# A change to a kernel

A Trainium2 kernel in raw Bass. Each change is traced through the code before it is run; then its result is given, and at the end why.

## The inputs

From the reference program:

~~~python
D_MODEL = 2048
BATCH = 1
SEQ = 512
DEPTH = 1
MEM_LEN = 256
A_HEADS = 6
A_HEAD_DIM = 128
A_KV_RANK = 256
IDX_HEADS = 16
IDX_DIM = 64
TOPK_MAX = 256
Q_BLOCK = 128
B_HEADS = 12
B_KV_HEADS = 2
B_HEAD_DIM = 64
WINDOW = 128
BAND_BLOCK = 128
C_HEADS = 4
C_HEAD_DIM = 128
NUM_BUCKETS = 32
MAX_DISTANCE = 128
EPS = 1e-6
A_WIDTH = A_HEADS * A_HEAD_DIM
B_WIDTH = B_HEADS * B_HEAD_DIM
B_KV_WIDTH = B_KV_HEADS * B_HEAD_DIM
C_WIDTH = C_HEADS * C_HEAD_DIM
N_BRANCH = 3
IN_SIZES = (A_WIDTH, A_KV_RANK, IDX_HEADS * IDX_DIM, IDX_DIM, IDX_HEADS, A_WIDTH,
            B_WIDTH, B_KV_WIDTH, B_KV_WIDTH, B_WIDTH,
            C_WIDTH, C_WIDTH,
            N_BRANCH * D_MODEL)
IN_COLS = sum(IN_SIZES)
HEAD_DIM = 64
MIX_WIDTH = D_MODEL
N_HEADS_A = (MIX_WIDTH // 2) // HEAD_DIM
N_HEADS_B = (MIX_WIDTH // 2) // HEAD_DIM
WIDTH_A = N_HEADS_A * HEAD_DIM
WIDTH_B = N_HEADS_B * HEAD_DIM
IN_WIDTH = 4 * WIDTH_A + 4 * WIDTH_B
T5_MAX_DISTANCE = 1024
GRID_W = 64
NA_ROWS = 8
def setup_inputs(seed=0):
    out = dict(first_inputs(seed))
    for name, value in second_inputs(seed + 1).items():
        if name != "x":
            out[name + "_2"] = value
    return out
def setup_inputs(seed=0):
    import zlib
    import numpy as np
    out = dict(_drawn_inputs(seed))
    spreads = {}
    factors = {'norm_g': 4.299,
     'kv_norm_g': 8.0,
     'idx_k_ln_g': 7.492,
     'idx_k_ln_b': 8.0,
     'q_norm_a': 8.0,
     'k_norm_a': 8.0,
     'q_norm_b': 8.0,
     'k_norm_b': 8.0,
     'sinks_b': 27.52,
     'mem_norm_g': 8.0,
     'q_norm_c': 8.0,
     'k_norm_c': 8.0,
     'gate_bias': 8.0,
     't5_bias_2': 7.757,
     'na_rpb_2': 6.154,
     'ln_bias_2': 2.842}
    for name, (base, spread) in spreads.items():
        noise = np.random.default_rng([zlib.crc32(name.encode()), seed]).standard_normal(out[name].shape)
        drawn = base * np.exp(spread * noise) if base else spread * noise
        out[name] = __import__('jax').numpy.asarray(drawn.astype(out[name].dtype))
    for name, factor in factors.items():
        out[name] = (out[name] * factor).astype(out[name].dtype)
    return out
~~~

## The kernel

This version passes the check below. Parts that the changes do not touch are left out, as marked.

~~~python
from contextlib import ExitStack
import numpy as np
import concourse.bass as bass
from concourse import mybir
F32 = mybir.dt.float32
F32R = mybir.dt.float32r
ACT = mybir.ActivationFunctionType
ALU = mybir.AluOpType
AX = mybir.AxisListType
P = 128
D, T, MEM = 2048, 512, 256
KT = D // P
# ... lines 13 to 28 left out
G_UP, G_WO, G_IN2, G_OUT2 = 52, 60, 68, 100
# ... lines 30 to 94 left out
def build_kernel(nc, wst, xt_in, mem_in, par_in, con_in, pos_in, tab1_in, tab2_in, rpb_in, lng_in, lnb_in, out):
# ... lines 96 to 113 left out
    with ctx:
# ... lines 115 to 322 left out
        def split_hi(act, c, s, early=False):
            act.wait_ge(w_loaded[s], 8 * (c - s) - 16)
            act.wait_ge(chunk_used, c - 3 if early else c - 1)
            act.activation(w_hi[s][:], w_raw[s][:], ACT.Copy).then_inc(hi_ready, 1)
        def split_lo(dve, c, s):
            dve.wait_ge(hi_ready, c + 1)
            dve.tensor_tensor(w_lo[s][:], w_raw[s][:], w_hi[s][:].bitcast(F32), ALU.subtract).then_inc(lo_ready, 1)
# ... lines 330 to 380 left out
        PARTS_1 = ((0, 3), (3, 6), (6, 10), (10, 14), (14, 15), (15, 16))
        PARTS_2 = ((0, 4), (4, 8), (14, 15), (8, 10), (10, 14), (15, 16))
# ... lines 383 to 416 left out
        def _(sp):
# ... lines 418 to 458 left out
            with sp.Fori(G_IQ, G_OUT2 + 1) as g:
# ... lines 460 to 465 left out
            def load_y(n):
                k0, k1 = PARTS_2[Y_LOADS[n]]
                sp.dma_start(o_raw[:, k0:k1, :], y_d[k0:k1].rearrange("n p t -> p n t")).then_inc(y_loaded[n], 16)
            sp.wait_ge(chunk_used, 2 * G_OUT2 - 1)
# ... lines 470 to 473 left out
            last_weights(2 * G_OUT2 + 2)
            sp.wait_ge(chunk_used, 2 * G_OUT2)
# ... lines 476 to 479 left out
            for c in range(2 * G_OUT2 + 3, 2 * N_GROUPS):
# ... lines 481 to 494 left out
        def _(pe):
# ... lines 496 to 797 left out
            def up_group(j, first=False):
                for s in range(2):
                    chunk_ready(pe, 2 * j + (2 * G_UP + s))
                    for kt in range(CK):
                        k = CK * s + kt
                        if first:
                            parts_split(pe, k, PARTS_1, 0)
# ... lines 805 to 930 left out
            def y_split(pe, k):
                for n, (k0, k1) in enumerate(PARTS_2):
                    if k == k0:
                        pe.wait_ge(oh_s, len(PARTS_1) + n + 1)
                        pe.wait_ge(olo_s, len(PARTS_1) + n + 1)
# ... lines 936 to 947 left out
            def early_products(c, kts):
                if 0 in kts:
                    chunk_ready(pe, 2 * G_OUT2 + c)
# ... lines 951 to 967 left out
            def out_group(n_out, s):
# ... lines 969 to 979 left out
                for c in range(4):
# ... lines 981 to 990 left out
                    if not early:
                        chunk_ready(pe, 2 * G_OUT2 + 4 * n_out + c)
# ... lines 993 to 997 left out
            for b in range(TB):
# ... lines 999 to 1004 left out
                for c in range(4):
                    if b == 0:
                        chunk_ready(pe, 2 * G_OUT2 + 12 + c)
# ... lines 1008 to 1015 left out
        def _(act):
# ... lines 1017 to 1079 left out
            split_hi(act, 8, 0, early=True)
            act.wait_ge(rs_s, 3)
            act.activation(ssk[:, 8:16], ssk[:, 0:8], ACT.Sqrt).then_inc(rt_s, 1)
            split_hi(act, 9, 1, early=True)
# ... lines 1084 to 1087 left out
            for c in (9, 10, 11):
                if c > 9:
                    split_hi(act, c, c % 2)
                for i in range(4 * (c - 8), 4 * (c - 8) + 4):
                    tr_hi(i)
            split_hi(act, 12, 0)
            act.wait_ge(w_loaded[1], 16 * 5)
            copy(ik_hi_w[:], w_raw[1][:]).then_inc(hi_ready, 1)
            def hi2(g):
                split_hi(act, 2 * g + 1, 1)
                split_hi(act, 2 * g + 2, 0)
# ... lines 1099 to 1111 left out
            split_hi(act, 14, 0)
# ... lines 1113 to 1128 left out
            split_hi(act, 2 * G_IQ, 0)
            kv_out(1)
            split_hi(act, 2 * G_IQ + 1, 1)
# ... lines 1132 to 1137 left out
            split_hi(act, 2 * G_IQ + 2, 0)
            root(4, 24)
            split_hi(act, 2 * G_IQ + 3, 1)
            iq_out(G_IQ, 0)
            split_hi(act, 2 * G_IQ + 4, 0)
            root(5, 8)
            split_hi(act, 2 * G_IQ + 5, 1)
            iq_out(G_IQ + 1, 1)
            split_hi(act, 2 * G_IQ + 6, 0)
            split_hi(act, 2 * G_IQ + 7, 1)
            iq_out(G_IQ + 2, 0)
            split_hi(act, 2 * G_IQ + 8, 0)
# ... lines 1150 to 1182 left out
            def idx_act(i, last=False):
                for par in range(2):
                    g, t = 2 * i + (G_MIX + par), 2 * i + par
                    for e in range(2):
# ... lines 1187 to 1192 left out
                        split_hi(act, 2 * g + (1 + e), 1 - e)
# ... lines 1194 to 1234 left out
            def mix_item(kind, it0, i, par, last=False):
                it = 2 * i + (it0 + par)
                g = 2 * i + (G_MIX + 6 + it0 + par)
                for hs in range(4):
                    if hs == 0:
                        split_hi(act, 2 * g + 1, 1)
                    att_act(kind, it, hs, params[:, bass.ds(4 * i + (PAR["sink"][0] + 2 * par), 2)] if kind == "B" else None, last)
                    if hs == 2:
                        split_hi(act, 2 * g + 2, 0)
                if last:
                    act.wait_ge(o_ready, 18)
                    for p in range(2):
                        part_hi(PARTS_1, p, 1)
                mix_out(g, i, par, 6 + it0)
            for kind, it0, n in (("B", 2, ITEMS_B), ("C", 8, ITEMS_C), ("A", 12, ITEMS_A)):
                with act.Fori(0, n // 2 - (kind == "A")) as i:
                    for par in range(2):
                        mix_item(kind, it0, i, par)
            for par in range(2):
                mix_item("A", 12, ITEMS_A // 2 - 1, par, last=(par == 1))
            for p in range(2, 4):
                part_hi(PARTS_1, p, 1)
            split_hi(act, 2 * G_UP + 1, 1)
            for p in range(4, 6):
                part_hi(PARTS_1, p, 1)
            def up_hi_out(j):
                act.wait_ge(up_ch, 5 * j + 5)
                copy(act_a[0][:, bass.ds(2 * j, 2), :], m_acc[:], scale=0.5).then_inc(up_hi, 1)
            split_hi(act, 2 * G_UP + 2, 0)
            up_hi_out(0)
            with act.Fori(1, 8) as j:
                hi2(j + G_UP)
                up_hi_out(j)
            with act.Fori(0, 4) as i:
                for s in range(2):
                    g = 2 * i + (G_WO + s)
                    hi2(g)
                    act.wait_ge(x1f_s, 4 * i + (2 * s + 6))
                    copy(act_b[0][:, bass.ds(4 * i + 2 * s, 2), :], stage[s][:]).then_inc(x1h_s, 1)
            def exp2(kind, step, cc):
                u, w = unit_of(step, cc), 512 if kind == "A2" else 256
                slot, off = at2(kind, cc)
                for e in range(2):
                    pr = prob[:, 2 * slot + e, off:off + w]
                    act.wait_ge(m2_ready, 2 * u + (e + 1))
                    act.activation(pr, pr, ACT.Exp, bias=nmx[:, cc, e:e + 1], accum_out=rs[:, cc, e:e + 1]).then_inc(e2_ready, 1)
            def last_hi(k, par):
                act.wait_ge(o2_ready, k + 1)
                copy(act_b[0][:, k, :], o_st[par][:]).then_inc(oh_s, 1)
            def y_hi(p):
                k0, k1 = PARTS_2[p]
                act.wait_ge(y_loaded[Y_LOADS.index(p)], 32)
                copy(act_b[0][:, k0:k1, :], o_raw[:, k0:k1, :]).then_inc(oh_s, 1)
            def pair_step(step, par, kind, before, new, final=False):
                for cc in range(4):
                    g = 2 * step + (G_IN2 + cc // 2)
                    if kind:
                        split_hi(act, 2 * g + (cc % 2 + 1), 1 - cc % 2)
                        if cc % 2 == 0:
                            for c in (cc, cc + 1):
                                exp2(kind, step, c)
                    if new:
                        if not kind:
                            split_hi(act, 2 * g + (cc % 2 + 1), 1 - cc % 2)
                        if cc == 1:
                            summed(g)
                            dst, src = q_rows(new, qkvg[1 - par][0][:], bank[0][:])
                            copy(dst, src)
                            dst, src = q_rows(new, q_raw[new == "N2"][:], bank[0][:])
                            copy(dst, src).then_inc(ev_act, 1)
                        elif cc == 3:
                            if final:
                                for p in range(2):
                                    y_hi(p)
                            summed(g)
                            if not (isinstance(step, int) and step == 0):
                                act.wait_ge(ev_dve, evac_dve(step - 1, 1))
                            act.activation(th_2[:, par, :], bank[in2_banks(kind, cc)[1]][:], ACT.Tanh, scale=0.5).then_inc(ev_act, 1)
            pair_step(0, 1, None, None, "A2")
            pair_step(1, 0, "A2", None, "A2")
            with act.Fori(0, 3) as i:
                pair_step(2 * i + 2, 1, "A2", "A2", "A2")
                pair_step(2 * i + 3, 0, "A2", "A2", "A2")
            pair_step(8, 1, "A2", "A2", "N2")
            pair_step(9, 0, "M2", "A2", "N2")
            with act.Fori(0, 2) as i:
                pair_step(2 * i + 10, 1, "M2", "M2", "N2")
                pair_step(2 * i + 11, 0, "M2", "M2", "N2")
            pair_step(14, 1, "M2", "M2", "N2")
            pair_step(15, 0, "M2", "M2", "N2", final=True)
            split_hi(act, 2 * G_OUT2 + 1, 1)
            for c in range(4):
                exp2("M2", 16, c)
            last_hi(14, 0)
# ... lines 1329 to 1334 stand in the diff
                act.wait_ge(w_loaded[c % 2], 8 * (2 * G_OUT2 + c - c % 2) - 16)
                act.wait_ge(chunk_used, 2 * G_OUT2 + (12 if c == 15 else 11))
                act.activation(last_hi_w[c - 12][:], w_raw[c % 2][:], ACT.Copy).then_inc(hi_ready, 1)
            def rows_out(n_out):
                for c in range(1 if n_out else 3, 5):
# ... lines 1340 to 1346 stand in the diff
                        last_split_hi(c)
                act.wait_ge(chunk_used, 2 * G_OUT2 + 4 * n_out + 4)
                for b in range(2):
                    last = copy(z[:, b, 512 * n_out:512 * n_out + 512], bank[4 * (n_out % 2) + b][:])
                last.then_inc(ev_act, 1)
            for n_out in range(3):
                rows_out(n_out)
            for b in range(TB):
                act.wait_ge(ln_e, b + 1)
                act.activation(ssk[:, b:b + 1], rsk[:, b:b + 1], ACT.Sqrt).then_inc(rt2_s, 1)
        @block.vector
        def _(dve):
            for first, n in ((l_ready, 8), (m_ready, 8), (p_ready, 8), (pt_dve, 4), (o_ready, 2), (i_acc, 6),
                             (up_ev, 3), (up_lo, 1), (x1f_s, 4), (ev_dve, 4)):
                dve.sem_inc(first, n)
            def scaled(dst, src, by):
                return dve.tensor_scalar(dst, src, by, None, ALU.mult)
            dve.wait_ge(par_s, 16)
            def mem_lo(m, halves=(0, 1)):
                for n in halves:
                    dve.wait_ge(mh_s, 2 * m + n + 1)
                    dve.scalar_tensor_tensor(out=mem_t[1][:, 2 * m + n, :], in0=mem_raw[:, m, n * MEM:(n + 1) * MEM],
                                             scalar=pcol("mem_g", 2 * m + n), in1=mem_t[0][:, 2 * m + n, :].bitcast(F32),
                                             op0=ALU.mult, op1=ALU.subtract).then_inc(ml_s, 1)
            def first_split_lo(c, kt):
                cols = slice(512 * kt, 512 * kt + 512)
                dve.wait_ge(first_hi if kt < 3 else hi_ready, 3 * c + kt + 1 if kt < 3 else c + 1)
                dve.tensor_tensor(lo_m[c][:, cols], raw_m[c][:, cols], hi_m[c][:, cols].bitcast(F32), ALU.subtract)\
                    .then_inc(first_lo if kt < 3 else lo_ready, 1)
            def mem_out(kv):
                dve.wait_ge(chunk_used, 4 * kv + 4)
                dve.wait_ge(rs_s, 2)
                scaled((mem_kn, mem_vn)[kv][:, 0, :], bank[2 * kv][:], rstd[:, 0:1]).then_inc(ev_dve, 1)
            def rows_copied(jobs):
                for n in jobs:
                    _, _, a, b, dst = BIAS_JOBS[n]
                    dve.wait_ge(pb_s, n - n % 2 + 2)
                    dve.tensor_copy(dst, bank[n % 4][0:dst.shape[0], 0:b - a]).then_inc(pe_s, 1)
            def tr_scale(i):
                dve.wait_ge(rbc_s, 1)
                if i >= 2:
                    dve.wait_ge(tt_s, i - 1)
                    dve.wait_ge(tl_s, i - 1)
                dve.scalar_tensor_tensor(out=tr_h[i % 2][:], in0=x_raw[:, i, :], scalar=pcol("norm_g", i),
                                         in1=rbc[:], op0=ALU.mult, op1=ALU.mult).then_inc(th_s, 1)
            def tr_lo(i):
                dve.wait_ge(tt_s, i + 1)
                dve.tensor_tensor(act_a[1][:, i, :], tr_h[i % 2][:], act_a[0][:, i, :].bitcast(F32), ALU.subtract)\
                    .then_inc(tl_s, 1)
            for c in range(4):
                for kt in range(4):
                    mem_lo(2 * c + kt // 2, (kt % 2,))
                    first_split_lo(c, kt)
            def mem_split_lo(c):
                dve.wait_ge(hi_ready, c + 1)
                dve.tensor_tensor(lo_m[c % 4][:], raw_m[c % 4][:], hi_m[c % 4][:].bitcast(F32), ALU.subtract).then_inc(lo_ready, 1)
            mem_split_lo(4)
            mem_split_lo(5)
            dve.wait_ge(sq_used, 4)
            dve.tensor_copy(row_sums[0][:], bank[6][:, 0:256]).then_inc(rows_s, 1)
            mem_split_lo(6)
            dve.wait_ge(stm_s, 1)
            dve.tensor_scalar(ssq[:, 0:4], bank[5][:, 0:4], 1.0 / D, EPS, ALU.mult, ALU.add).then_inc(rs_s, 1)
            mem_split_lo(7)
            dve.wait_ge(rt_s, 1)
            dve.reciprocal(rstd[:, 0:4], ssq[:, 4:8]).then_inc(rs_s, 1)
            mem_out(0)
            dve.wait_ge(sq_used, 12)
            dve.tensor_copy(row_sums[1][:], bank[7][:, 0:256]).then_inc(rows_s, 1)
            dve.wait_ge(stx_s, 1)
            dve.tensor_scalar(ssk[:, 0:8], bank[5][:, 8:16], 1.0 / D, EPS, ALU.mult, ALU.add).then_inc(rs_s, 1)
            dve.wait_ge(rt_s, 2)
            dve.reciprocal(rsk[:, 0:8], ssk[:, 8:16]).then_inc(rs_s, 1)
            dve.wait_ge(rs_s, 4)
            for b in range(TB):
                last = scaled(rdiag[:, b, :], ident, rsk[:, 2 * b:2 * b + 1])
            last.then_inc(rd_s, 1)
            split_lo(dve, 8, 0)
            dve.wait_ge(rb_s, 1)
            dve.tensor_copy(rbc[:], bank[7][:]).then_inc(rbc_s, 1)
            tr_scale(0)
            for i in range(KT):
# ... lines 1429 to 1433 left out
                if i == 1:
                    split_lo(dve, 9, 1)
                if i == 2:
                    mem_out(1)
                if i in (6, 10):
                    split_lo(dve, 9 + i // 4, (9 + i // 4) % 2)
# ... lines 1440 to 1446 left out
            split_lo(dve, 12, 0)
# ... lines 1448 to 1454 left out
            def lo2(g):
                split_lo(dve, 2 * g + 1, 1)
                split_lo(dve, 2 * g + 2, 0)
# ... lines 1458 to 1484 left out
            split_lo(dve, 14, 0)
            dve.wait_ge(sp_h, 1)
            dve.tensor_tensor(ckv_t[1][:], ckv_f[:], ckv_t[0][:].bitcast(F32), ALU.subtract).then_inc(sp_l, 1)
            split_lo(dve, 15, 1)
# ... lines 1489 to 1513 left out
            split_lo(dve, 2 * G_IQ, 0)
            kv_out(1, range(1, TB))
            split_lo(dve, 2 * G_IQ + 1, 1)
# ... lines 1517 to 1543 left out
            split_lo(dve, 2 * G_IQ + 2, 0)
            key_sums(range(TB))
            means(24, P)
            split_lo(dve, 2 * G_IQ + 3, 1)
# ... lines 1548 to 1556 left out
            split_lo(dve, 2 * G_IQ + 4, 0)
# ... lines 1558 to 1564 left out
            split_lo(dve, 2 * G_IQ + 5, 1)
# ... lines 1566 to 1572 left out
            split_lo(dve, 2 * G_IQ + 6, 0)
            keys_out((0, 1))
            split_lo(dve, 2 * G_IQ + 7, 1)
            iq_out(G_IQ + 2, 0)
            split_lo(dve, 2 * G_IQ + 8, 0)
# ... lines 1578 to 1600 left out
            for s in range(2):
                split_lo(dve, 2 * (G_Q + s) + 1, 1)
                if s == 0:
                    mem_keys_out()
                split_lo(dve, 2 * (G_Q + s) + 2, 0)
# ... lines 1606 to 1637 left out
            def idx_dve(i, last=False):
                for par in range(2):
                    g, t = 2 * i + (G_MIX + par), 2 * i + par
                    for e in range(2):
# ... lines 1642 to 1649 left out
                        split_lo(dve, 2 * g + (1 + e), 1 - e)
# ... lines 1651 to 1734 left out
            def mix_item(kind, it0, i, par, last=False):
# ... lines 1736 to 1744 left out
                for hs in range(4):
                    att_dve(kind, it, hs, lambda: split_lo(dve, 2 * g + 1, 1), last, **kw)
                    if hs == 2:
                        split_lo(dve, 2 * g + 2, 0)
# ... lines 1749 to 1778 left out
            def part_lo(parts, p, before):
                k0, k1 = parts[p]
                dve.wait_ge(oh_s, before + p + 1)
                dve.tensor_tensor(act_b[1][:, k0:k1, :], o_raw[:, k0:k1, :], act_b[0][:, k0:k1, :].bitcast(F32),
                                  ALU.subtract).then_inc(olo_s, 1)
            for p in range(4):
                part_lo(PARTS_1, p, 0)
            split_lo(dve, 2 * G_UP + 1, 1)
            for p in range(4, 6):
                part_lo(PARTS_1, p, 0)
            def up_out(j):
# ... lines 1790 to 1795 left out
                if not (isinstance(j, int) and j == 0):
                    split_lo(dve, 2 * g + 1, 1)
# ... lines 1798 to 1801 left out
                split_lo(dve, 2 * g + 2, 0)
# ... lines 1803 to 1887 left out
                        last = dve.scalar_tensor_tensor(
                            out=ov, in0=bank[O_BANK][:, P * cb:P * cb + P].rearrange("p (r c) -> p r c", c=16),
                            scalar=0.5, in1=gv, op0=ALU.mult, op1=ALU.mult)
                last.then_inc(o2_ready, 1)
            def last_lo(k, par, n):
                dve.wait_ge(oh_s, len(PARTS_1) + n)
                dve.tensor_tensor(act_b[1][:, k, :], o_st[par][:], act_b[0][:, k, :].bitcast(F32), ALU.subtract)\
                    .then_inc(olo_s, 1)
            def beat_dve(kind, before, step, cc, par, split):
                if cc % 2 == 0:
                    if cc == 0 and kind == "A2":
                        dve.wait_ge(b2_loaded[par], bias2_count(step, par))
                    elif cc == 0:
                        dve.wait_ge(nb_ready, 2 * step - 16)
                    for c in (cc, cc + 1):
                        soft2_a(kind, step, c, par)
                    split()
                    for c in (cc, cc + 1):
                        soft2_b(kind, step, c)
                        if kind == "A2" or c % 2:
                            flip2(kind, step, c)
                else:
                    if before == ("A2" if cc == 1 else "M2"):
                        gated2(before, step - 1, 1 - par)
                    split()
            def pair_step(step, par, kind, before, new, final=False):
                for cc in range(4):
                    g = 2 * step + (G_IN2 + cc // 2)
                    split = lambda: split_lo(dve, 2 * g + (cc % 2 + 1), 1 - cc % 2)
                    if kind:
                        beat_dve(kind, before, step, cc, par, split)
                    if new:
                        if not kind:
                            split()
                        if cc == 1:
                            summed(g)
                            q_l, k_l = qk_lo(new, 1 - par)
                            q_h, k_h = qkvg[1 - par][0:2]
                            if new == "A2" and isinstance(step, int) and step == 0:
                                for s in range(2):
                                    dve.wait_ge(x1_out[s], 80)
                            dve.tensor_scalar(k_h[:], bank[1][:], HD2 ** -0.5, None, ALU.mult).then_inc(x1h_s, 1)
                            dve.wait_ge(x1h_s, step + 11)
                            dve.scalar_tensor_tensor(out=k_l[:], in0=bank[1][:], scalar=HD2 ** -0.5, in1=k_h[:].bitcast(F32),
                                                     op0=ALU.mult, op1=ALU.subtract).then_inc(ev_dve, 1)
                            dve.wait_ge(ev_act, evac_act(step, 0))
                            dve.tensor_tensor(q_l[:], q_raw[new == "N2"][:], q_h[:].bitcast(F32), ALU.subtract)\
                                .then_inc(x1l_s, 1)
                        elif cc == 3:
                            if final:
                                part_lo(PARTS_2, 0, len(PARTS_1))
                            summed(g)
                            if not (isinstance(step, int) and step < 2):
                                dve.wait_ge(v2_stored, 64 * step - 64)
                                dve.nop(nofuse=True)
                            dst, src = qkvg[1 - par][2][:], bank[in2_banks(kind, cc)[0]][:]
                            if new == "N2":
                                dst, src = dst.rearrange("p (w r c) -> p w r c", w=2, r=8), src.rearrange("p (r w c) -> p w r c", w=2, r=8)
                            dve.transpose(dst, src)
                            dve.wait_ge(ev_act, evac_act(step, 1))
                            if kind == "M2":
                                dve.wait_ge(o2_ready, step - 1)
                            dve.scalar_tensor_tensor(out=qkvg[1 - par][3][:], in0=th_2[:, par, :], scalar=1.0,
                                                     in1=bank[in2_banks(kind, cc)[1]][:], op0=ALU.add,
                                                     op1=ALU.mult).then_inc(ev_dve, 1)
            pair_step(0, 1, None, None, "A2")
            pair_step(1, 0, "A2", None, "A2")
            with dve.Fori(0, 3) as i:
                pair_step(2 * i + 2, 1, "A2", "A2", "A2")
                pair_step(2 * i + 3, 0, "A2", "A2", "A2")
            pair_step(8, 1, "A2", "A2", "N2")
            pair_step(9, 0, "M2", "A2", "N2")
            with dve.Fori(0, 2) as i:
                pair_step(2 * i + 10, 1, "M2", "M2", "N2")
                pair_step(2 * i + 11, 0, "M2", "M2", "N2")
            pair_step(14, 1, "M2", "M2", "N2")
            pair_step(15, 0, "M2", "M2", "N2", final=True)
            dve.wait_ge(nb_ready, 16)
            for cc in range(2):
                soft2_a("M2", 16, cc, 1)
# ... lines 1968 to 1983 stand in the diff
            def last_split_lo(c):
                dve.wait_ge(hi_ready, 2 * G_OUT2 + c + 1)
# ... lines 1986 to 1992 stand in the diff
                    for c in range(13, 16):
                        last_split_lo(c)
                dve.wait_ge(chunk_used, 2 * G_OUT2 + 4 * n_out + 4)
                cols = slice(512 * n_out, 512 * n_out + 512)
                for b in range(2, TB):
                    last = dve.tensor_copy(z[:, b, cols], bank[4 * (n_out % 2) + b][:])
                last.then_inc(ev_dve, 1)
                dve.wait_ge(ev_dve, EV_DVE_OUT + n_out + 1)
                dve.wait_ge(ev_act, EV_ACT_OUT + n_out + 1)
                for b in range(TB):
                    last = dve.bn_stats(st_z[:, b, 6 * n_out:6 * n_out + 6], z[:, b, cols])
                last.then_inc(st_s, 1)
            for n_out in range(3):
                rows_out(n_out)
            dve.wait_ge(ln_loaded, 32)
            for b in range(TB):
                dve.wait_ge(blk_done, b + 1)
                dve.bn_stats(st_z[:, b, 18:24], bank[4 + b][:]).then_inc(st_s, 1)
                dve.wait_ge(st_s, b + 4)
                dve.bn_aggr(mv[:, b, :], st_z[:, b, :]).then_inc(ln_s, 1)
                dve.wait_ge(ln_s, 2 * b + 1)
                dve.tensor_scalar(rsk[:, b:b + 1], mv[:, b, 1:2], LN_EPS, None, ALU.add).then_inc(ln_e, 1)
                dve.scalar_tensor_tensor(out=z[:, b, 0:1536], in0=z[:, b, 0:1536], scalar=mv[:, b, 0:1],
                                         in1=ln_g[:, 0:1536], op0=ALU.subtract, op1=ALU.mult)
                dve.scalar_tensor_tensor(out=z[:, b, 1536:2048], in0=bank[4 + b][:], scalar=mv[:, b, 0:1],
                                         in1=ln_g[:, 1536:2048], op0=ALU.subtract, op1=ALU.mult).then_inc(ln_m, 1)
                dve.wait_ge(rt2_s, b + 6)
                dve.reciprocal(rsk[:, b:b + 1], ssk[:, b:b + 1]).then_inc(ln_s, 1)
                dve.wait_ge(ln_s, 2 * b + 2)
                dve.wait_ge(ln_m, b + 1)
                for c0, c1 in OUT_PIECES[b]:
                    dve.scalar_tensor_tensor(out=z[:, b, c0:c1], in0=z[:, b, c0:c1], scalar=rsk[:, b:b + 1],
                                             in1=ln_b[:, c0:c1], op0=ALU.mult, op1=ALU.add).then_inc(ln_v, 1)
        @block.gpsimd
        def _(pool):
            pool.memset(warm[:], 0.0).then_inc(warm_s, 1)
            pool.wait_ge(ev_act, 5)
            pool.wait_ge(ev_dve, 6)
            for h in range(HEADS_C):
                pool.dma_start(v_d[6 + h, :, 0:256].rearrange("p (b c) -> p b c", c=P),
                               mem_vn[:, :, h * P:(h + 1) * P]).then_inc(kst_v, 16)
            for n, done in enumerate(staged_out + o_out + x1_out + y_out):
                pool.dma_start(first_d[n:n + 1, :], con_in[n:n + 1, 0:16]).then_inc(done, 16)
            def bias_rows(dst, src):
                pool.dma_start(dst.ap(), src.unsqueeze(1).to_broadcast(list(dst.shape))).then_inc(brow_out, 16)
            pool.wait_ge(ev_dve, 7)
            for j in range(ITEMS_B):
                pool.dma_start(v_d[j].rearrange("p (b c) -> p b c", c=P),
                               bkv_n[:, :, 64 + 64 * (j // 3):192 + 64 * (j // 3)]).then_inc(kst_v, 16)
            pool.wait_ge(kv_act, 8)
            pool.wait_ge(kv_dve, 8)
            for h in range(HEADS_A):
                pool.dma_start(v_d[10 + h].rearrange("p (b c) -> p b c", c=P),
                               v_nat[:, :, h * P:(h + 1) * P]).then_inc(kst_v, 16)
            def tiles(dst, i):
                return dst[bass.ds(i, 2)].rearrange("n p t -> p n t")
            def iq_store(g):
                pool.wait_ge(ev_act, g)
                pool.wait_ge(ev_dve, g)
                pool.dma_start(iq_d[2 * (g - G_IQ):2 * (g - G_IQ) + 2].rearrange("n p t -> p n t"), stage[g % 2][:])\
                    .then_inc(staged_out[g % 2], 16)
            pool.wait_ge(pe_s, 6)
            iq_store(G_IQ)
            bias_rows(rows_a, rows_1a[:])
            pool.wait_ge(sp_o, 3)
            for j in range(ITEMS_B):
                pool.dma_start(k_d[j], kt_b[:, j // 3, :]).then_inc(kst_k, 16)
            iq_store(G_IQ + 1)
            bias_rows(rows_b, rows_1b[:])
            iq_store(G_IQ + 2)
            bias_rows(rows_2d, rows_2[:])
            pool.wait_ge(sp_o, 7)
            for h in range(HEADS_A):
                pool.dma_start(k_d[10 + h], kt_a[:, h, :]).then_inc(kst_k, 16)
            iq_store(G_IQ + 3)
            bias_rows(rows_n, rpb_in.rearrange("h r c -> h (r c)"))
            pool.wait_ge(sp_o, 8)
            for h in range(HEADS_C):
                pool.dma_start(k_d[6 + h, :, 0:256], kt_c[:, h, :]).then_inc(kst_k, 16)
            pool.wait_ge(kst_v, 256)
# ... lines 2073 to 2162 left out
            for p in range(4):
                load_part(o_d, PARTS_1, p)
# ... lines 2165 to 2167 left out
            load_part(o_d, PARTS_1, 4)
            pool.wait_ge(o_out[1], 144)
            load_part(o_d, PARTS_1, 5)
# ... lines 2171 to 2300 left out
            for n_out in range(2, 4):
                pool.wait_ge(chunk_used, 2 * G_OUT2 + 4 * n_out - 4)
# ... lines 2303 to 2354 left out
~~~

## The check

Each version is built for the chip and then run in the instruction-level simulator with its race detector on. The run must end, and the outputs must be finite and agree with the reference within bounds. A version can fail by a data race, a semaphore race, a deadlock, NaN or inf, wrong values, a read of memory that it has not written, or a refusal by the build. The simulator fills memory that was never written with NaN and refuses most reads of bytes that still belong to an earlier tile.

## Change 1, to the kernel above

~~~diff
--- before.py
+++ after.py
@@ -1329,6 +1329,7 @@
             y_hi(3)
             y_hi(4)
             split_hi(act, 2 * G_OUT2 + 2, 0)
+            split_hi(act, 2 * G_OUT2 + 3, 1)
             last_hi(15, 1)
             act.drain().then_inc(barrier, 1)
             def last_split_hi(c):
@@ -1340,7 +1341,7 @@
                     if c == 3:
                         act.wait_ge(xr_loaded[(n_out + 1) % 2], 16 * ((n_out + 1) // 2) + 80)
                         copy(xw[(n_out + 1) % 2][:], xw[(n_out + 1) % 2][:], scale=ALPHA).then_inc(x1_scaled, 1)
-                    if 4 * n_out + c < 13:
+                    if 4 * n_out + c < 13 and n_out + c > 3:
                         split_hi(act, 2 * G_OUT2 + 4 * n_out + c, c % 2)
                 if n_out == 2:
                     for c in range(13, 16):
@@ -1968,16 +1969,17 @@
             split_lo(dve, 2 * G_OUT2 + 1, 1)
             for cc in range(2, 4):
                 soft2_a("M2", 16, cc, 1)
+            part_lo(PARTS_2, 1, len(PARTS_1))
             for cc in range(4):
                 soft2_b("M2", 16, cc)
                 if cc % 2:
                     flip2("M2", 16, cc)
-            part_lo(PARTS_2, 1, len(PARTS_1))
             gated2("M2", 15, 0)
             last_lo(14, 0, 3)
             part_lo(PARTS_2, 3, len(PARTS_1))
             part_lo(PARTS_2, 4, len(PARTS_1))
             split_lo(dve, 2 * G_OUT2 + 2, 0)
+            split_lo(dve, 2 * G_OUT2 + 3, 1)
             gated2("M2", 16, 1)
             last_lo(15, 1, 6)
             dve.drain().then_inc(barrier, 1)
@@ -1986,7 +1988,7 @@
                 dve.tensor_tensor(last_lo_w[c - 12][:], w_raw[c % 2][:], last_hi_w[c - 12][:].bitcast(F32),
                                   ALU.subtract).then_inc(lo_ready, 1)
             def rows_out(n_out):
-                for c in range(1 if n_out else 3, 5):
+                for c in range(1 if n_out else 4, 5):
                     if 4 * n_out + c < 13:
                         split_lo(dve, 2 * G_OUT2 + 4 * n_out + c, c % 2)
                 if n_out == 2:
~~~

### Trace

1. The hunks in order.
- ACT, before `last_hi(15, 1)`: adds `split_hi(act, 2 * G_OUT2 + 3, 1)`, touching `w_raw[1]`, `w_hi[1]`, `hi_ready`, and waits on `w_loaded[1]` and `chunk_used`.
- ACT `rows_out`: the guard of `split_hi` gains `and n_out + c > 3`.
- DVE: `part_lo(PARTS_2, 1, len(PARTS_1))` moves ahead of the `soft2_b`/`flip2` loop, touching `act_b[1][:, 4:8]`, `o_raw`, `oh_s`, `olo_s`.
- DVE, before `gated2("M2", 16, 1)`: adds `split_lo(dve, 2 * G_OUT2 + 3, 1)`, touching `w_lo[1]`, `hi_ready`, `lo_ready`.
- DVE `rows_out`: the range for `n_out == 0` starts at 4 instead of 3.

2. The added ACT split. With G_OUT2 = 100 it is chunk 203. It waits for `w_loaded[1]` at 8 * 202 - 16 = 1600 and `chunk_used` at 202, then raises `hi_ready` to 204. Does it wait on work that itself needs `last_hi(15, 1)`? A `chunk_used` of 202 means chunks up to 201 are consumed. If an output chunk holds four k tiles, as four chunks per `n_out` over 16 tiles suggest, chunk 201 needs tiles 4 to 7, which is PARTS_2 part 1. `y_split` at k = 4 asks for `oh_s` and `olo_s` of 6 + 1 + 1 = 8. `y_hi(1)` and the moved `part_lo` supply them earlier in their queues. PE's order in `early_products` and SP's loads around lines 476 to 494 are left out, so this cannot be closed fully; no printed line shows a cycle.

3. The moved `part_lo`. It waits `oh_s >= 6 + 1 + 1 = 8`, which ACT reaches with `y_hi(0)` and `y_hi(1)` inside `pair_step(15, ..., final=True)`. It reads `o_raw[:, 4:8]` and `act_b[0][:, 4:8]`, both ready once `oh_s` is 8. Was `act_b[1][:, 4:8]` free? The y loads behind that count are issued after `sp.wait_ge(chunk_used, 2 * G_OUT2 - 1)`, and the tile range matches the one ACT overwrites in `act_b[0]` under the same order. The order of `olo_s` increments is unchanged: part 0, part 1, tile 14, parts 3 and 4, tile 15. No fault found here.

4. The added DVE split. `dve.wait_ge(hi_ready, c + 1)` is 204, met by step 2's increment. It writes `w_lo[1]` after ACT has seen `chunk_used` 202, so the former chunk 201 is consumed. `lo_ready` still goes up in chunk order: 202, then 203, then 204 from `rows_out(0)` with c = 4.

5. The ACT guard, by hand. Is chunk 203 the only one it drops?
- n_out = 0: c = 3 gives 3 > 3, false, so 203 is skipped as intended. c = 4 gives 4 > 3, so 204 is split and `hi_ready` becomes 205.
- n_out = 1: c = 1 gives 2, false, so chunk 205 is skipped. c = 2 gives 3, false, so 206 is skipped. c = 3 gives 4, so 207 is split. c = 4 gives 208.
- n_out = 2: c = 1 gives 3, false, so 209 is skipped. c = 2 splits 210, c = 3 splits 211 and c = 4 splits 212.

The new term adds `n_out + c`, not `4 * n_out + c`. Chunks 205, 206 and 209 lose their high halves on ACT.

6. The DVE side, by hand. Its guard is still `4 * n_out + c < 13`, and for n_out = 1 the range is 1 to 4. `split_lo(dve, 205, 1)` therefore waits for `hi_ready >= 206`. ACT left it at 205.

7. Can ACT supply the 206th count from a later chunk? ACT in `rows_out(1)` passes c = 1 and c = 2 with nothing issued, waits `xr_loaded`, scales `xw`, and enters `split_hi(act, 207, 1)`. That needs `act.wait_ge(chunk_used, c - 1)`, 206, meaning chunk 205 is consumed. PE consumes it behind `chunk_ready(pe, 2 * G_OUT2 + 4 * n_out + c)`, whose body is left out; its name and the two split counters indicate the halves of chunk 205. Those come only from `split_hi`/`split_lo` of 205: the first is never issued, and the second stands at `hi_ready` 206.

The cycle is ACT waiting for PE on chunk 205, PE waiting for DVE's `lo_ready` (and `hi_ready`), and DVE waiting for ACT's `hi_ready`. ACT executes its queue in order (the Trainium skill's PSUM page calls ScalarE and VectorE queues strict FIFO), so no later increment can pass the blocked one.

8. Ranking. Output group 0 can finish: 200 to 203 are split, and 204 is ready for group 1. The stall then comes at chunk 205 on every schedule, before any output row is finished. Steps 2 to 4 show no printed fault that would be met earlier. The wrong guard makes three engines wait for ever, so a hang is the forecast.

Verdict before the run: it deadlocks (chance of passing: 2 in 100).

### Result

The version deadlocked.

~~~text
DeadlockException: Deadlock detected!
simulate(): machine quiescent with 11 timeline(s) still parked — deadlock:
  Core 0: ACT waits for SP, SP waits for DVE, DVE waits for ACT.
  The program has branches, so an instruction said to be still to come may never run.
  Core 0: ACT is stuck at I-10584 (EventSemaphore, just before kernel.py:326): w_loaded1 (Sem101) is 1616 and must be >= 1632. SP I-319 (DMACopy, kernel.py:465) would add 16, but SP is stuck at it; 4 more instructions would add to it.
  Core 0: SP is stuck at I-319 (DMACopy, kernel.py:465): lo_ready (Sem105) is 205 and must be >= 206. DVE I-14165 (TensorTensor, kernel.py:329) would add 1, but DVE is stuck at it; 10 more instructions would add to it.
  Core 0: DVE is stuck at I-14165 (TensorTensor, kernel.py:329): hi_ready (Sem104) is 205 and must be >= 206. ACT I-10585 (Activation, kernel.py:326) would add 1, but comes 1 instruction after I-10584, where ACT is stuck; 7 more instructions would add to it.
  Core 0: PL is stuck at I-15469 (EventSemaphore, just bef
~~~

## Trying a fix

Step 5 found it: the guard drops chunks 205, 206 and 209. DVE's 206 against `hi_ready` 205 is chunk 205. ACT's 1632 is chunk 207; SP, waiting for `lo_ready` 206, replaces step 7's PE link. The PL line is cut.

~~~diff
--- before.py
+++ after.py
@@ -1342,5 +1342,5 @@
                         act.wait_ge(xr_loaded[(n_out + 1) % 2], 16 * ((n_out + 1) // 2) + 80)
                         copy(xw[(n_out + 1) % 2][:], xw[(n_out + 1) % 2][:], scale=ALPHA).then_inc(x1_scaled, 1)
-                    if 4 * n_out + c < 13 and n_out + c > 3:
+                    if 3 < 4 * n_out + c < 13:
                         split_hi(act, 2 * G_OUT2 + 4 * n_out + c, c % 2)
                 if n_out == 2:
~~~

The guard now skips only chunk 203, already split before `last_hi(15, 1)`, and issues 204 to 212 once each, matching DVE's `split_lo` calls. `hi_ready` then reaches 206 after chunk 205. The failed run had already passed both added splits and the barrier. Left-out waits in the later output groups could still hide a race, but their splits return to the sequence of the passing version, so a pass is likely. Chance of passing: 89 in 100.

The patched version passed the check.

The patched version passed: ACT and DVE now both split chunks 204 to 212 in these loops, and the simulator's checks found no further fault. This cures the fault without adding a wait and gives up nothing of the change. Both early splits and the moved `part_lo` stay, but no run tested any of them alone; the patched version was not run on a chip.

## Why change 1 failed

DVE's `split_lo` waits for `hi_ready` of c + 1, so the count follows the chunk number only if ACT issues one high half for every chunk, in order. Before the change both engines' loops began at c = 3 for `n_out` = 0 and shared the guard `4 * n_out + c < 13`. A chip would hang too (not run): these are unsatisfiable semaphore waits, a cause that the Trainium skill's page on debugging hangs lists.

The trace in hindsight. Step 5 decided it: its trips for all three groups hold, and so does step 6's count.

Step 7 is false in its cycle: "The cycle is ACT waiting for PE on chunk 205, PE waiting for DVE's `lo_ready`". ACT stops one line earlier in `split_hi`, at the `w_loaded[1]` wait, before the `chunk_used` wait of 206, and the third engine is SP. PE's link rested on the left-out body of `chunk_ready`.

Step 2 guessed the tiles of chunk 201 and left the order of PE and SP open. The patched version, which keeps the added splits and the moved `part_lo`, passed with that order, which settles it for the simulator.

To carry over. When a split is hoisted out of a loop and a guard is added to skip it there, list the chunk numbers the guard drops on each engine and trip, and compare the two engines' lists. An engine stops at the first unmet wait in a helper, so read its waits in order before naming the engines of a cycle.
